# A change to a kernel

A Trainium2 kernel in raw Bass. Each change is traced through the code before it is run; then its result is given, and at the end why.

## The inputs

From the reference program:

~~~python
D_MODEL = 1024
BATCH = 1
SEQ = 128
DEPTH = 2
DEC_BATCH = 1
DEC_SEQ = 256
PAST_LEN = 128
GRID_W = 64
HEAD_DIM = 64
NA_HEADS = 8
NA_WIN_R = 8
NA_WIN_C = 16
NA_QC = 16
NA_KC = NA_QC + NA_WIN_C
GQA_HEADS = 8
GQA_KV_HEADS = 2
QKV_WIDTH = 3 * NA_HEADS * HEAD_DIM + (GQA_HEADS + 2 * GQA_KV_HEADS) * HEAD_DIM
ATTN_OUT_WIDTH = (NA_HEADS + GQA_HEADS) * HEAD_DIM
ROPE_BASE = 10000.0
Q_BLOCK = 128
SGU_CHUNK = 128
SGU_GROUPS = 8
SGU_WIDTH = 2 * D_MODEL
FFN_HIDDEN = 2816
N_MOD = 9
N_ATTN_LAYERS = (DEPTH + 1) // 2
N_SGU_LAYERS = DEPTH // 2
EPS = 1e-6
NEG_INF = -1e30
kernel_name = 'hybrid_na_gqa_gmlp_diffusion_step'
~~~

The reference program's inputs, by name, type and shape:

~~~text
x_prompt: float32 [1, 128, 1024]
x_sample: float32 [1, 256, 1024]
cache_na_k: float32 [1, 1, 128, 8, 64]
cache_na_v: float32 [1, 1, 128, 8, 64]
cache_gqa_k: float32 [1, 1, 128, 2, 64]
cache_gqa_v: float32 [1, 1, 128, 2, 64]
c: float32 [1, 1024]
c_ctx: float32 [1024]
norm_g: float32 [2, 3, 1024]
mod_w: float32 [2, 1024, 9216]
mod_b: float32 [2, 9216]
ffn1_w_gu: float32 [2, 1024, 5632]
ffn1_w_down: float32 [2, 2816, 1024]
ffn2_w_gu: float32 [2, 1024, 5632]
ffn2_w_down: float32 [2, 2816, 1024]
attn_w_in: float32 [1, 1024, 2304]
attn_w_out: float32 [1, 1024, 1024]
na_q_g: float32 [1, 64]
na_k_g: float32 [1, 64]
na_rpb: float32 [1, 8, 15, 31]
gqa_q_g: float32 [1, 64]
gqa_k_g: float32 [1, 64]
sgu_w_in: float32 [1, 1024, 4096]
sgu_v_g: float32 [1, 2048]
sgu_w_s: float32 [1, 8, 128, 128]
sgu_b_s: float32 [1, 8, 128]
sgu_w_out: float32 [1, 2048, 1024]
~~~

## The kernel

This version passes the check below. Parts that the changes do not touch are left out, as marked.

~~~python
from contextlib import ExitStack
import numpy as np
import concourse.bass as bass
from concourse import mybir
ALU = mybir.AluOpType
ACT = mybir.ActivationFunctionType
AX = mybir.AxisListType
F32 = mybir.dt.float32
F32R = mybir.dt.float32r
P = 128
D = 1024
KD = D // P
NCTX, NLAT = 128, 256
T = NCTX + NLAT
TT = T // P
CTX, LAT = slice(0, NCTX), slice(NCTX, T)
DEPTH = 2
F = 2816
GU = F // 256
KF = F // P
NMOD = 9
HD = 64
NH = 8
KVW = 128
GRID = 64
ROWS = NLAT // GRID
SW = 2 * D
KS = SW // P
NG = 8
EPS = 1e-6
PW = 2048
MB = 256
NMB = NMOD * D // MB
MOD_FIRST = 2 * D // MB
TOEP = 2 * GRID - 1
NDR = 15
BANDC = 31
ORDER = (4, 5, 6, 7, 0, 1, 2, 3)
Q_F = (0, 46, 79, 136)
Q_IN0, Q_OUT0 = 33, 42
Q_V, Q_U, Q_OUT1 = 112, 120, 128
Q_END = 169
MOD_AT = (8, 32, 52)
MOD_DN = 9
MOD_M = 28
SPARE = T
def outs_until(block):
    sizes = [MOD_FIRST] + [1] * GU + [MOD_DN, 4] + ([1] * GU + [MOD_DN]) * 2
    n = have = 0
    while have < block:
        have += sizes[n]
        n += 1
    return n
def build(nc, t_in, t_out, toep_dram):
    (x_prompt, x_sample, ck_na, cv_na, ck_g, cv_g, c, c_ctx, norm_g, mod_w, mod_b, w_gu1, w_dn1, w_gu2, w_dn2,
     w_attn, w_o, na_q_g, na_k_g, na_rpb, g_q_g, g_k_g, w_sgu, v_g, w_s, b_s, w_sgo, rope, mask, consts) = t_in
    y_p, y_s, o_nak, o_nav, o_gk, o_gv = t_out
    ctx = ExitStack()
    with ctx:
        def sb(name, shape, dt=F32, scope=ctx):
            return scope.enter_context(nc.sbuf_tensor(name, shape, dt))
        def sem(name):
            return ctx.enter_context(nc.semaphore(name))
# ... lines 64 to 68 left out
        tmp = sb("tmp", [P, 4, T])
        with ExitStack() as s:
            macc = sb("macc", [P, 2, 2, MB], scope=s)
        sq = sb("sq", [P, 2, T])
# ... lines 73 to 132 left out
        act_hi = sb("act_hi", [P, KF, T], F32R)
        act_lo = sb("act_lo", [P, KF, T], F32R)
        ps = ctx.enter_context(nc.psum_tensor("ps", [P, 8, 512], F32))
# ... lines 136 to 143 left out
        msum_done = sem("msum_done")
        mod_done = sem("mod_done")
# ... lines 146 to 203 left out
        wsT_done = sem("wsT_done")
# ... lines 205 to 213 left out
        stored = sem("stored")
        block = ctx.enter_context(nc.Block())
        dve_steps = [0]
        def gu_src(w_gu, layer, g0, i, up):
            v = w_gu[layer].rearrange("(k p) n -> p k n", p=P)
            return v[:, :, bass.ds(F * up + 256 * (g0 + i), 256)]
        def dn_src(w, j0, i):
            v = w.rearrange("(j c p) n -> p j c n", c=2, p=P)
            return v[:, bass.ds(j0 + 2 * i, 1), :, :]
        def col_src(w, g):
            return w.rearrange("(k p) n -> p k n", p=P)[:, :, 256 * g:256 * g + 256]
        FFN = [(w_gu1, w_dn1, 0), (w_gu2, w_dn2, 0), (w_gu1, w_dn1, 1), (w_gu2, w_dn2, 1)]
        def loop_pairs(f, eng, pair, straight=1, first=0):
            block = (lambda g: MOD_AT[f] + g) if f < 3 else (lambda g: None)
            for g in range(first, straight):
                pair(g, 0, block(g))
            its = (GU - straight) // 2
            with eng.Fori(0, its) as i:
                pair(straight, 2 * i, block(straight))
                pair(straight + 1, 2 * i, block(straight + 1))
            for g in range(straight + 2 * its, GU):
                pair(g, 0, block(g))
        def panels_after_first(n, step, eng):
            its = (n - 2) // 2
            with eng.Fori(0, its) as i:
                step(1, i)
                step(2, i)
            for j in range(1 + 2 * its, n - 1):
                step(j, 0)
        def hsq_view(w):
            return tmp[:, 0:2, :].rearrange("p a t -> p (a t)")[:, 0:TT * w].rearrange("p (a w) -> p a w", a=TT)
        def rot_view():
            return tmp[:, 0:2, :].rearrange("p a t -> p (a t)")[:, 0:(NH + 2) * HD].rearrange("p (h d) -> p h d", d=HD)
        def tr_groups():
            return ([(qT_na[:, n, :], T) for n in range(4)] + [(kT_na[:, n, :], T + P) for n in range(4)]
                    + [(qT_g[:, n, :], T) for n in range(4)] + [(kT_g[:, :], T + P)])
        @block.sync
        def _(sp):
            def panel(q0, i, src, shape):
                if q0 >= 2:
                    sp.wait_ge(lo_done, q0 + 2 * i - 1)
                dst = raw[q0 % 2][:, :].rearrange(shape[0], **shape[1])
                sp.dma_start(dst, src).then_inc(raw_in[q0 % 2], 16)
            KN = ("p (k n) -> p k n", dict(k=KD))
            JCN = ("p (j c n) -> p j c n", dict(j=1, c=2))
            def mod_block(b0, ii):
                if b0 >= MOD_FIRST + 2:
                    sp.wait_ge(macc_done, b0 + ii - MOD_FIRST - 1)
                elif b0 >= 2:
                    sp.wait_ge(mod_pe, b0 - 1)
                layer = b0 // NMB
                v = mod_w[layer].rearrange("(k p) n -> p k n", p=P)
                sp.dma_start(mraw[b0 % 2][:, :, :], v[:, :, bass.ds(MB * (b0 - NMB * layer + ii), MB)]) \
                    .then_inc(mraw_in[b0 % 2], 16)
            def for_panels(n, step, eng):
                its = (n - 2) // 2
                with eng.Fori(0, its) as i:
                    step(1, i)
                    step(2, i)
                for j in range(1 + 2 * its, n):
                    step(j, 0)
            def down(q0, w, n, block=None):
                def step(j0, i):
                    panel(q0 + j0, i, dn_src(w, j0, i), JCN)
                    if block is not None and j0 < MOD_DN:
                        mod_block(block + j0, 2 * i)
                step(0, 0)
                for_panels(n, step, sp)
            def gate_up(f):
                w_gu, _, layer = FFN[f]
                def pair(g0, ii, b):
                    panel(Q_F[f] + 2 * g0, ii, gu_src(w_gu, layer, g0, ii, 0), KN)
                    panel(Q_F[f] + 2 * g0 + 1, ii, gu_src(w_gu, layer, g0, ii, 1), KN)
                    if b is not None:
                        mod_block(b, ii)
                loop_pairs(f, sp, pair, straight=4 if f == 1 else 1, first=1 if f == 0 else 0)
            sp.dma_start(vec[0:8, 0, :], c_ctx.rearrange("(k p) -> k p", p=P)).then_inc(c_in, 16)
            sp.dma_start(vec[8:16, 0, :], c.rearrange("b (k p) -> (b k) p", p=P)).then_inc(c_in, 16)
            sp.dma_start(ident[:, :], consts[0]).then_inc(const_in, 16)
            mod_block(0, 0)
            mod_block(1, 0)
            sp.dma_start(x_tok[:, 0, :], x_prompt[0]).then_inc(x_in, 16)
            sp.dma_start(x_tok[:, 1:3, :], x_sample[0].rearrange("(a p) n -> p a n", p=P)).then_inc(x_in, 16)
            for layer in range(DEPTH):
                sp.dma_start(vec[0:NMOD * KD, 1 + layer, :], mod_b[layer].rearrange("(m p) -> m p", p=P)).then_inc(vec_in, 16)
            sp.dma_start(vec[0:DEPTH * 3 * KD, 3, :], norm_g.rearrange("l j (k p) -> (l j k) p", p=P)).then_inc(vec_in, 16)
            sp.dma_start(vec[0:KS, 4, :], v_g[0].rearrange("(k p) -> k p", p=P)).then_inc(vec_in, 16)
            for b in range(2, MOD_FIRST):
                mod_block(b, 0)
            panel(0, 0, gu_src(w_gu1, 0, 0, 0, 0), KN)
            panel(1, 0, gu_src(w_gu1, 0, 0, 0, 1), KN)
            mod_block(MOD_FIRST, 0)
            sp.wait_ge(zero_set, 1)
            sp.dma_start(toep[:, GRID - 16:GRID - 16 + BANDC], na_rpb[0].rearrange("h r c -> (h r) c")) \
# ... lines 308 to 317 left out
            sp.wait_ge(toep_in, 16)
            sp.dma_start(toep_dram, toep[:, :]).then_inc(toep_out, 16)
            sp.wait_ge(toep_out, 16)
            for r in range(ROWS):
                for hh in range(NH):
                    src = bass.AP(toep_dram.tensor, (NDR * hh + 7 - r) * TOEP, [[1, GRID], [TOEP, ROWS], [1, GRID]])
                    dst = bias[GRID * (r % 2):GRID * (r % 2) + GRID, r // 2, hh, :].rearrange("p (a b) -> p a b", a=ROWS)
                    sp.dma_start(dst, src).then_inc(bias_in, 16)
            gate_up(0)
            down(Q_F[0] + 2 * GU, w_dn1[0], GU, MOD_AT[0] + GU)
            for g in range(9):
                panel(Q_IN0 + g, 0, col_src(w_attn[0], g), KN)
                if 3 <= g < 7:
                    mod_block(MOD_M + g - 3, 0)
            down(Q_OUT0, w_o[0], KD // 2)
            sp.wait_ge(qkv_dve, 9)
            sp.wait_ge(qkv_act, 3)
            sp.dma_start(o_nak[0, 0], k_na[:, 0, :, :]).then_inc(stored, 16)
            sp.dma_start(o_nav[0, 0].rearrange("s h d -> s (h d)"), v_na[:, 0, :]).then_inc(stored, 16)
            sp.dma_start(o_gk[0, 0], qk_g[:, 0, NH:NH + 2, :]).then_inc(stored, 16)
            sp.dma_start(o_gv[0, 0].rearrange("s h d -> s (h d)"), vg_[:, 0, :]).then_inc(stored, 16)
            gate_up(1)
            down(Q_F[1] + 2 * GU, w_dn2[0], GU, MOD_AT[1] + GU)
            gate_up(2)
            down(Q_F[2] + 2 * GU, w_dn1[1], GU, MOD_AT[2] + GU)
            for g in range(8):
                panel(Q_V + g, 0, col_src(w_sgu[0], 8 + g), KN)
                if g == 1:
                    sp.wait_ge(pe_done, Q_V)
                    sp.dma_start(ws_row[:, :, :], w_s[0].rearrange("g t s -> t g s")).then_inc(ws_in, 16)
                    sp.dma_start(bsb[:, :, :], b_s[0].rearrange("(o g) t -> o g t", o=1).to_broadcast([P, NG, P])) \
                        .then_inc(ws_in, 16)
            for g in range(8):
                panel(Q_U + g, 0, col_src(w_sgu[0], g), KN)
            down(Q_OUT1, w_sgo[0], KS // 2)
            gate_up(3)
            down(Q_F[3] + 2 * GU, w_dn2[1], GU)
            for half in (1, 0):
                cols = slice(512 * half, 512 * half + 512)
                sp.wait_ge(y_done, 4 if half else 8)
                sp.dma_start(y_p[0][:, cols], y_tok[:, 0, cols]).then_inc(stored, 16)
                sp.dma_start(y_s[0].rearrange("(a p) n -> p a n", p=P)[:, :, cols], y_tok[:, 1:3, cols]).then_inc(stored, 16)
            sp.wait_ge(stored, 16 * 8)
        @block.gpsimd
        def _(pool):
            nc.gpsimd.memset(ones[:, :], 1.0).then_inc(ones_set, 1)
            nc.gpsimd.memset(mhalf[:, :], -0.5).then_inc(ones_set, 1)
            nc.gpsimd.memset(toep[:, :], 0.0).then_inc(zero_set, 1)
            def norm(n):
                for k in range(1, KD - 1):
                    pool.wait_ge(sq_done, KD * n + k + 1)
                    if k == 1:
                        if n:
                            pool.wait_ge(stat_done, n)
                        nc.gpsimd.tensor_tensor(sqsum[:, :], sq[:, 0, :], sq[:, 1, :], ALU.add).then_inc(acc_done, 1)
                    else:
                        pool.wait_ge(acc_done, 6 * n + k - 1)
                        nc.gpsimd.tensor_tensor(sqsum[:, :], sqsum[:, :], sq[:, k % 2, :], ALU.add).then_inc(acc_done, 1)
                pool.wait_ge(ms_done, n + 1)
                nc.gpsimd.tensor_tensor(rs[:, :], ms[:, :], mhalf[:, 0:TT], ALU.pow).then_inc(rs_done, 1)
# ... lines 378 to 397 left out
        def _(act):
            steps = [0]
            def split(q0, i):
                if q0 >= Q_END:
                    return
                act.wait_ge(raw_in[q0 % 2], 16 * (q0 // 2 + 1 + i))
                if q0 >= 2:
                    act.wait_ge(pe_done, q0 + 2 * i - 1)
                nc.scalar.activation(w_hi[q0 % 2][:, :], raw[q0 % 2][:, :], ACT.Copy).then_inc(hi_done, 1)
            def squares(n):
                for k, m in enumerate(ORDER):
                    act.wait_ge(h_done, KD * n + k + 1)
                    if k >= 2:
                        act.wait_ge(acc_done, 6 * n + max(1, k - 2))
                    elif n:
                        act.wait_ge(stat_done, n)
                    nc.scalar.activation(sq[:, k % 2, :], h[:, m, :], ACT.Square).then_inc(sq_done, 1)
            def make_x(n, j):
                layer, seg = j
                base = (layer * NMOD + 3 * seg) * KD
                act.wait_ge(mvec, n + 1)
                for k in range(KD):
                    act.wait_ge(t_done, KD * n + k + 1)
                    for cond, cols in ((0, CTX), (1, LAT)):
                        last = nc.scalar.activation(tmp[:, k % 4, cols], tmp[:, k % 4, cols], ACT.Identity,
                                                    bias=modT[:, base + k, cond:cond + 1], scale=aT[:, k, cond:cond + 1])
                    last.then_inc(xm_done, 1)
                    act.wait_ge(xm_done, KD * n + k + 1)
                    nc.scalar.activation(x_hi[:, k, :], tmp[:, k % 4, :], ACT.Copy).then_inc(xh_done, 1)
            def ffn(f):
                q = Q_F[f]
                def pair(g0, i, b):
                    done = PAIRS[f] + g0 + i
                    act.wait_ge(pe_done, q + 2 * g0 + 1 + 2 * i)
                    if PAIRS[f] + g0:
                        act.wait_ge(actl_done, done)
                    nc.scalar.activation(tmp[:, 0:2, :], ps[:, 0:2, 0:T], ACT.Silu).then_inc(silu_done, 1)
                    split(q + 2 * g0 + 2, i)
                    act.wait_ge(mul_done, done + 1)
                    nc.scalar.activation(act_hi[:, bass.ds(2 * g0 + 2 * i, 2), :], tmp[:, 0:2, :], ACT.Copy) \
                        .then_inc(acth_done, 1)
                    split(q + 2 * g0 + 3, i)
                loop_pairs(f, act, pair)
            def down(q0, n):
                split(q0 + 2, 0)
                panels_after_first(n, lambda j0, i: split(q0 + j0 + 2, i), act)
            act.wait_ge(c_pe, 1)
            nc.scalar.activation(cT[:, :, :].rearrange("p k c -> p c k"),
                                 ps[:, 0, 0:16].rearrange("p (c k) -> p c k", c=2), ACT.Silu).then_inc(c_done, 1)
            squares(0)
            split(0, 0)
            split(1, 0)
            make_x(0, (0, 0))
            act.wait_ge(toep_out, 16)
            ffn(0)
            down(Q_F[0] + 2 * GU, GU)
            squares(1)
            make_x(1, (0, 1))
            split(Q_IN0 + 1, 0)
            for g in range(9):
                act.wait_ge(pe_done, Q_IN0 + g + 1)
                if g in (4, 5, 8):
# ... lines 460 to 463 left out
                    last.then_inc(qkv_act, 1)
                if g not in (4, 5):
                    m = g if g < 4 else g - 2
                    w = 256 if g < 8 else 128
# ... lines 468 to 477 left out
            def softmax(b):
                n = NCTX if b % 3 == 0 else T
                act.wait_ge(nmax_done, b + 1)
                if b >= 3:
                    act.wait_ge(pT_pe, b - 2)
                nc.scalar.activation(prob[:, b % 3, 0:n], ps[:, b % 3, 0:n], ACT.Exp, bias=nmax[:, b % 3:b % 3 + 1],
                                     accum_out=rsum[:, b % 3:b % 3 + 1]).then_inc(exp_done, 1)
            def put_pT(b):
                hh, kind = divmod(b, 3)
                act.wait_ge(pT_pe, b + 1)
                if hh >= 2 and kind == 0:
                    act.wait_ge(o_pe, hh - 1)
                if kind == 0:
                    nc.scalar.activation(pT_ctx[:, hh % 2, :], ps[:, 3 + b % 3, 0:P], ACT.Copy).then_inc(pT_done, 1)
                else:
                    nc.scalar.activation(pT_lat[:, hh % 2, :, P * (kind - 1):P * kind],
                                         ps[:, 3 + b % 3, 0:T].rearrange("p (k q) -> p k q", k=3), ACT.Copy) \
                        .then_inc(pT_done, 1)
            def o_hi(pair):
                act.wait_ge(o_pe, 2 * pair + 2)
                nc.scalar.activation(x_hi[:, pair, :], ps[:, 6 + pair % 2, 0:T], ACT.Copy).then_inc(oh_done, 1)
# ... lines 499 to 521 left out
            for g in range(2):
                act.wait_ge(ws_pe, g + 1)
                nc.scalar.activation(wsT[:, 4 * g:4 * g + 4, :], ps[:, 4 + g, :].rearrange("p (g t) -> p g t", g=4), ACT.Copy) \
                    .then_inc(wsT_done, 1)
            for g in range(8):
                act.wait_ge(pe_done, Q_V + g + 1)
# ... lines 528 to 538 left out
            for g in range(8):
# ... lines 540 to 544 left out
                act.wait_ge(mul_done, done + 1)
                nc.scalar.activation(act_hi[:, 2 * g:2 * g + 2, :], tmp[:, 0:2, :], ACT.Copy).then_inc(acth_done, 1)
                split(Q_U + g + 2, 0)
            down(Q_OUT1, KS // 2)
# ... lines 549 to 558 left out
        def _(dve):
            def link(ins):
                dve_steps[0] += 1
                ins.then_inc(dve_self, 1)
                dve.wait_ge(dve_self, dve_steps[0])
            def split(q0, i):
                if q0 >= Q_END:
                    return
                dve.wait_ge(hi_done, q0 + 2 * i + 1)
                nc.vector.tensor_tensor(w_lo[q0 % 2][:, :], raw[q0 % 2][:, :], w_hi[q0 % 2][:, :].bitcast(F32),
                                        ALU.subtract).then_inc(lo_done, 1)
            def mod_sum(b0, ii):
                m = b0 - MOD_FIRST
                dve.wait_ge(mraw_in[b0 % 2], 16 * (b0 // 2 + 1) + 8 * ii)
                if m >= 2:
                    dve.wait_ge(msum_done, m + ii - 1)
                for k in range(KD):
                    for cond in range(2):
                        acc = macc[:, b0 % 2, cond, :]
                        w, cc = mraw[b0 % 2][:, k, :], cT[:, k, cond:cond + 1]
                        if k == 0:
                            last = nc.vector.tensor_scalar(acc, w, cc, None, ALU.mult)
                        else:
                            dve.wait_ge(mchain, 15 * m + 15 * ii + 2 * k + cond - 1)
                            last = nc.vector.scalar_tensor_tensor(acc, w, cc, acc, ALU.mult, ALU.add)
                        if (k, cond) != (KD - 1, 1):
                            last.then_inc(mchain, 1)
                last.then_inc(macc_done, 1)
            def mod_out(b0, ii, n, src, wait):
                dve.wait_ge(*wait)
                nc.vector.tensor_tensor(modT[:, bass.ds(2 * b0 + 2 * ii, 2 * n), :], src.rearrange("p (a c) -> p a c", c=2),
                                        mbT[:, bass.ds(2 * b0 + 2 * ii, 2 * n), None].to_broadcast([P, 2 * n, 2]), ALU.add) \
                    .then_inc(mod_done, 1)
            def vectors(n, j):
                layer, seg = j
                base = (layer * NMOD + 3 * seg) * KD
                dve.wait_ge(mod_done, outs_until((base + 2 * KD) // 2))
                if n:
                    dve.wait_ge(xm_done, KD * n)
                nc.vector.scalar_tensor_tensor(
                    aT[:, :, :], modT[:, base + KD:base + 2 * KD, :], 1.0,
                    ngT[:, (layer * 3 + seg) * KD:(layer * 3 + seg + 1) * KD, None].to_broadcast([P, KD, 2]),
                    ALU.add, ALU.mult).then_inc(mvec, 1)
            def gate(n, j, w):
                layer, seg = j
                base = (layer * NMOD + 3 * seg + 2) * KD
                dve.wait_ge(mod_done, outs_until((base + KD) // 2))
                link(nc.vector.tensor_scalar(gT[:, :, :], modT[:, base:base + KD, :], w, None, ALU.mult))
            def make_x(n, bank5=5):
                dve.wait_ge(stat_done, n + 1)
                nc.vector.tensor_scalar(ms[:, :], ps[:, 4, 0:TT], 1.0 / D, EPS, ALU.mult, ALU.add).then_inc(ms_done, 1)
                dve.wait_ge(rs_done, n + 1)
                nc.vector.tensor_tensor(sqsum[:, :].rearrange("p (a q) -> p a q", a=TT),
                                        ident[:, None, :].to_broadcast([P, TT, P]),
                                        rs[:, :, None].to_broadcast([P, TT, P]), ALU.mult).then_inc(diag_done, 1)
                dve.wait_ge(rb_done, n + 1)
                def t_of(k):
                    if k >= 4:
                        dve.wait_ge(xh_done, KD * n + k - 3)
                    nc.vector.tensor_tensor(tmp[:, k % 4, :], h[:, k, :], ps[:, 5, 0:T], ALU.mult).then_inc(t_done, 1)
                t_of(0)
                t_of(1)
                for k in range(KD):
                    dve.wait_ge(xh_done, KD * n + k + 1)
                    nc.vector.tensor_tensor(x_lo[:, k, :], tmp[:, k % 4, :], x_hi[:, k, :].bitcast(F32), ALU.subtract) \
                        .then_inc(x_done, 1)
                    if k + 2 < KD:
                        t_of(k + 2)
            def ffn(f):
                q = Q_F[f]
                def pair(g0, ii, b):
                    done = PAIRS[f] + g0 + ii
                    if b is not None:
                        mod_sum(b, ii)
                    split(q + 2 * g0 + 2, ii)
                    dve.wait_ge(pe_done, q + 2 * g0 + 2 + 2 * ii)
                    dve.wait_ge(silu_done, done + 1)
                    nc.vector.tensor_tensor(tmp[:, 0:2, :], ps[:, 2:4, 0:T], tmp[:, 0:2, :], ALU.mult).then_inc(mul_done, 1)
                    dve.wait_ge(acth_done, done + 1)
                    nc.vector.tensor_tensor(act_lo[:, bass.ds(2 * g0 + 2 * ii, 2), :], tmp[:, 0:2, :],
                                            act_hi[:, bass.ds(2 * g0 + 2 * ii, 2), :].bitcast(F32), ALU.subtract) \
                        .then_inc(actl_done, 1)
                    split(q + 2 * g0 + 3, ii)
                    if b is not None:
                        mod_out(b, ii, 1, ps[:, 6 + b % 2, 0:4], (msum_done, b + ii - MOD_FIRST + 1))
                loop_pairs(f, dve, pair)
            def down(q0, n, idx, j, w, block=None):
                def step(j0, i):
                    split(q0 + j0 + 2, i)
                    if block is not None and j0 < MOD_DN:
                        mod_sum(block + j0, 2 * i)
                step(0, 0)
                panels_after_first(n, step, dve)
                gate(idx, j, w)
                for k, m in enumerate(ORDER):
                    dve.wait_ge(out_done, KD * idx + k + 1)
                    for cond, cols in ((0, CTX), (1, LAT)):
                        last = nc.vector.scalar_tensor_tensor(h[:, m, cols], ps[:, m, cols], gT[:, m, cond:cond + 1],
                                                              h[:, m, cols], ALU.mult, ALU.add)
                    last.then_inc(h_done, 1)
                    if m == 5 and block is not None:
                        mod_out(block, 0, MOD_DN, ps[:, 5, SPARE:SPARE + 4 * MOD_DN],
                                (msum_done, block + MOD_DN - MOD_FIRST))
            dve.wait_ge(vecT_pe, 1)
            for layer in range(DEPTH):
                nc.vector.tensor_copy(mbT[:, layer * 72:layer * 72 + 72], ps[:, 1, 128 * layer:128 * layer + 72])
            nc.vector.tensor_copy(ngT[:, :], ps[:, 1, 256:256 + 48])
            nc.vector.tensor_copy(vgT[:, :], ps[:, 1, 384:384 + KS]).then_inc(vecT_done, 1)
            dve.wait_ge(vecT_done, 1)
            for k, m in enumerate(ORDER):
                dve.wait_ge(xT_pe, k + 1)
                nc.vector.tensor_copy(h[:, m, :], ps[:, 2 + k % 4, 0:T]).then_inc(h_done, 1)
            mod_out(0, 0, MOD_FIRST, ps[:, 6, 0:4 * MOD_FIRST], (mod_pe, MOD_FIRST))
            vectors(0, (0, 0))
            split(0, 0)
            split(1, 0)
            make_x(0)
            ffn(0)
            dve.wait_ge(tab_in, 16 * 11)
            for n in (0, 2):
                link(nc.vector.tensor_scalar(gain[:, n, :], gain[:, n, :], HD ** -0.5, None, ALU.mult))
            down(Q_F[0] + 2 * GU, GU, 0, (0, 0), 0.5, MOD_AT[0] + GU)
            vectors(1, (0, 1))
            make_x(1)
            split(Q_IN0 + 1, 0)
            for g in range(9):
                if g not in (4, 5):
                    m = g if g < 4 else g - 2
                    nh = 4 if g < 8 else 2
                    w = nh * HD
                    dve.wait_ge(hsq_done, m + 1)
# ... lines 690 to 738 left out
            def top(b):
                n = NCTX if b % 3 == 0 else T
                dve.wait_ge(s_pe, b + 1)
                if b >= 3:
                    dve.wait_ge(exp_done, b - 2)
                nc.vector.tensor_reduce(nmax[:, b % 3:b % 3 + 1], ps[:, b % 3, 0:n], AX.X, ALU.max, negate=True) \
                    .then_inc(nmax_done, 1)
            def normalise(b):
                n = NCTX if b % 3 == 0 else T
                dve.wait_ge(exp_done, b + 1)
                link(nc.vector.reciprocal(rinv[:, b % 3:b % 3 + 1], rsum[:, b % 3:b % 3 + 1]))
                nc.vector.tensor_scalar(prob[:, b % 3, 0:n], prob[:, b % 3, 0:n], rinv[:, b % 3:b % 3 + 1], None,
                                        ALU.mult).then_inc(prob_done, 1)
            def o_lo(pair):
                dve.wait_ge(oh_done, pair + 1)
                nc.vector.tensor_tensor(x_lo[:, pair, :], ps[:, 6 + pair % 2, 0:T], x_hi[:, pair, :].bitcast(F32),
                                        ALU.subtract).then_inc(ol_done, 1)
            for b in range(48 + 1):
                if b < 48:
                    top(b)
                if b >= 1:
                    normalise(b - 1)
                if b >= 12 and (b - 12) % 6 == 0:
                    o_lo((b - 12) // 6)
            o_lo(7)
            down(Q_OUT0, KD // 2, 1, (0, 1), 1.0)
            vectors(2, (0, 2))
            make_x(2)
            split(Q_F[1] + 1, 0)
            ffn(1)
            down(Q_F[1] + 2 * GU, GU, 2, (0, 2), 0.5, MOD_AT[1] + GU)
            vectors(3, (1, 0))
            make_x(3)
            split(Q_F[2] + 1, 0)
            ffn(2)
            down(Q_F[2] + 2 * GU, GU, 3, (1, 0), 0.5, MOD_AT[2] + GU)
            vectors(4, (1, 1))
            make_x(4)
            split(Q_V + 1, 0)
            for g in range(8):
                split(Q_V + g + 2, 0)
            dve.wait_ge(vss_done, 8)
            link(nc.vector.tensor_reduce(ms[:, :], vss[:, :, :], AX.X, ALU.add))
            nc.vector.tensor_scalar(ms[:, :], ms[:, :], 1.0 / SW, EPS, ALU.mult, ALU.add).then_inc(vms_done, 1)
            dve.wait_ge(vrs_done, 1)
            dve.wait_ge(wsT_done, 2)
            for t in range(TT):
                last = nc.vector.tensor_scalar(wsn[:, t, :, :], wsT[:, :, :], rs[:, t:t + 1], None, ALU.mult)
            last.then_inc(wsn_done, 1)
            dve.wait_ge(ws_in, 32)
            for d in range(KS):
                dve.wait_ge(sv_pe, d + 1)
                nc.vector.scalar_tensor_tensor(svb[:, d, :].rearrange("p (a t) -> p a t", a=TT),
                                               ps[:, d % 8, 0:T].rearrange("p (a t) -> p a t", a=TT), vgT[:, d:d + 1],
                                               bsb[:, d // 2, None, :].to_broadcast([P, TT, P]), ALU.mult, ALU.add) \
                    .then_inc(sv_done, 1)
            dve.wait_ge(sv_done, KS)
            for g in range(8):
                done = UPAIR + g
# ... lines 798 to 800 left out
                dve.wait_ge(acth_done, done + 1)
                nc.vector.tensor_tensor(act_lo[:, 2 * g:2 * g + 2, :], tmp[:, 0:2, :],
                                        act_hi[:, 2 * g:2 * g + 2, :].bitcast(F32), ALU.subtract).then_inc(actl_done, 1)
                split(Q_U + g + 2, 0)
            down(Q_OUT1, KS // 2, 4, (1, 1), 1.0)
            vectors(5, (1, 2))
            make_x(5)
            split(Q_F[3] + 1, 0)
            ffn(3)
            down(Q_F[3] + 2 * GU, GU, 5, (1, 2), 0.5)
        @block.tensor
        def _(pe):
            mm = nc.tensor.matmul
            def three(out, w, cols, xs, start, stop):
                mm(out, w[0][:, cols], xs[0], start=start, stop=False)
                mm(out, w[0][:, cols], xs[1], start=False, stop=False)
                return mm(out, w[1][:, cols], xs[0], start=False, stop=stop)
            def slot(q0):
                return w_hi[q0 % 2], w_lo[q0 % 2]
            def mod_mm(b):
                pe.wait_ge(mraw_in[b % 2], 16 * (b // 2 + 1))
                for a in range(2):
                    for k in range(KD):
                        last = mm(ps[:, 6, 4 * b + 2 * a:4 * b + 2 * a + 2], mraw[b % 2][:, k, P * a:P * a + P], cT[:, k, :],
                                  start=(k == 0), stop=(k == KD - 1))
                last.then_inc(mod_pe, 1)
            def mod_psum(b0, ii, bank, col, alone):
                pe.wait_ge(macc_done, b0 + ii - MOD_FIRST + 1)
                for a in range(2):
                    for cond in range(2):
                        last = mm(ps[:, bank, bass.ds(col + 2 * a + cond, 1)], macc[:, b0 % 2, cond, P * a:P * a + P],
                                  ones[:, 0:1], start=alone, stop=True, skip_group_check=not alone)
                last.then_inc(msum_done, 1)
            def feature_major(q0, i, bank, first_x=None):
                pe.wait_ge(lo_done, q0 + 2 * i + 1)
                for a in range(2):
                    for k in range(KD):
                        if first_x is not None and a == 0:
                            pe.wait_ge(x_done, first_x + k + 1)
                        last = three(ps[:, bank + a, 0:T], slot(q0), slice(256 * k + P * a, 256 * k + P * a + P),
                                     (x_hi[:, k, :], x_lo[:, k, :]), k == 0, k == KD - 1)
                last.then_inc(pe_done, 1)
# ... lines 843 to 856 left out
            def norm(n, last_sq_bank=None):
                pe.wait_ge(acc_done, 6 * n + 6)
                pe.wait_ge(sq_done, KD * n + KD)
                for t in range(TT):
                    tok = slice(P * t, P * t + P)
                    mm(ps[:, 4, t:t + 1], sqsum[:, tok], ones[:, 0:1], start=True, stop=False)
                    last = mm(ps[:, 4, t:t + 1], sq[:, 1, tok], ones[:, 0:1], start=False, stop=True)
                last.then_inc(stat_done, 1)
                pe.wait_ge(diag_done, n + 1)
                mm(ps[:, 5, 0:T], ones[:, :], sqsum[:, :], start=True, stop=True).then_inc(rb_done, 1)
            def ffn(f, n):
                q = Q_F[f]
                def pair(g0, ii, b):
                    done = PAIRS[f] + g0 + ii
                    first = g0 == 0
                    if not first:
                        pe.wait_ge(silu_done, done)
                    feature_major(q + 2 * g0, ii, 0, KD * n if first else None)
                    if not first:
                        pe.wait_ge(mul_done, done)
                    feature_major(q + 2 * g0 + 1, ii, 2)
                    if b is not None:
                        if g0 >= 2:
                            pe.wait_ge(mod_done, outs_until(b - 1) + ii)
                        mod_psum(b, ii, 6 + b % 2, 0, True)
                loop_pairs(f, pe, pair)
            def down(q0, n, idx, hi, lo, ready=None, block=None):
                def panel(j0, i, first=False, final=False):
                    pe.wait_ge(lo_done, q0 + j0 + 2 * i + 1)
                    if ready is not None and (first or final):
                        ready(pe, first)
                    for k, m in enumerate(ORDER):
                        if first and k == 4 and ready is not None:
                            ready(pe, None)
                        for c in range(2):
                            kk = slice(2 * j0 + c, 2 * j0 + c + 1) if isinstance(i, int) else bass.ds(2 * j0 + c + 4 * i, 1)
                            last = three(ps[:, m, 0:T], slot(q0 + j0), slice(1024 * c + P * m, 1024 * c + P * m + P),
                                         (hi[:, kk, :], lo[:, kk, :]), first and c == 0, final and c == 1)
                        if final:
                            last.then_inc(out_done, 1)
                    if not final:
                        last.then_inc(pe_done, 1)
                        if block is not None and 1 <= j0 <= MOD_DN:
                            mod_psum(block + j0 - 1, 2 * i, 5, SPARE + 4 * (j0 - 1) + 8 * i, False)
                    else:
                        pe.wait_ge(out_done, KD * idx + KD)
                        pe.sem_inc(pe_done, 1)
                panel(0, 0, first=True)
                panels_after_first(n, panel, pe)
                panel(n - 1, 0, final=True)
            def ready_ffn(f):
                def waits(eng, first):
                    if first:
                        eng.wait_ge(actl_done, PAIRS[f] + GU - 1)
                        if f < 3:
                            eng.wait_ge(mod_done, outs_until(MOD_AT[f] + GU))
                    elif first is None:
                        eng.wait_ge(mul_done, PAIRS[f] + GU)
                    else:
                        eng.wait_ge(actl_done, PAIRS[f] + GU)
                return waits
            pe.wait_ge(const_in, 16)
# ... lines 919 to 929 left out
                    last = nc.tensor.transpose(ps[:, 2 + k % 4, P * t:P * t + P], x_tok[:, t, P * m:P * m + P], ident[:, :])
                last.then_inc(xT_pe, 1)
            pe.wait_ge(ones_set, 2)
            pe.wait_ge(c_done, 1)
            for b in range(MOD_FIRST):
                mod_mm(b)
            pe.wait_ge(h_done, KD)
            norm(0)
            ffn(0, 0)
            down(Q_F[0] + 2 * GU, GU, 0, act_hi, act_lo, ready_ffn(0), MOD_AT[0] + GU)
            norm(1)
            for g in range(9):
                if g >= 2:
                    pe.wait_ge(qkv_dve, g - 1)
                    if g - 2 >= 4:
                        pe.wait_ge(qkv_act, min(g - 5, 2))
                token_major(Q_IN0 + g, 0, QBANK[g % 2], KD if g == 0 else None)
                if 4 <= g < 8:
                    mod_psum(MOD_M + g - 4, 0, 4, 4 * (g - 4), True)
            pe.wait_ge(qkv_dve, 9)
            pe.wait_ge(qkv_act, 3)
# ... lines 951 to 954 left out
            for g, (src, n, cache) in enumerate(groups):
                if g >= 8:
                    pe.wait_ge((tr_act, tr_dve)[g % 2], (g - 8) // 2 + 1)
                for t in range(TT):
                    last = nc.tensor.transpose(ps[:, g % 8, P * t:P * t + P],
                                               src[:, t, 2 * n:2 * n + 2, :].rearrange("p h d -> p (h d)"), ident[:, :])
                if cache is not None:
                    last = nc.tensor.transpose(ps[:, g % 8, T:T + P], cache, ident[:, :])
                last.then_inc(tr_pe, 1)
# ... lines 964 to 966 left out
            def scores(b):
# ... lines 968 to 976 left out
                if kind == 0:
                    mm(ps[:, b % 3, 0:P], qT[rows, 0:P], kT[rows, 0:P], start=True, stop=True).then_inc(s_pe, 1)
                else:
                    na = hh < NH
# ... lines 981 to 984 left out
            def p_transposes(b):
                pe.wait_ge(prob_done, b + 1)
                if b >= 3:
                    pe.wait_ge(pT_done, b - 2)
                for k in range(1 if b % 3 == 0 else 3):
                    last = nc.tensor.transpose(ps[:, 3 + b % 3, P * k:P * k + P], prob[:, b % 3, P * k:P * k + P], ident[:, :])
                last.then_inc(pT_pe, 1)
            def values(hh):
# ... lines 993 to 999 left out
                else:
                    kv = (hh - NH) // 4
                    v, cache, cols = vg_, vc_g, slice(HD * kv, HD * kv + HD)
                mm(out[:, 0:P], v[:, 0, cols], pT_ctx[:, hh % 2, :], start=True, stop=True)
                mm(out[:, P:T], v[:, 1, cols], pT_lat[:, hh % 2, 0, :], start=True, stop=False)
                mm(out[:, P:T], v[:, 2, cols], pT_lat[:, hh % 2, 1, :], start=False, stop=False)
                mm(out[:, P:T], cache[:, cols], pT_lat[:, hh % 2, 2, :], start=False, stop=True).then_inc(o_pe, 1)
            for b in range(48 + 4):
                if b < 48:
                    scores(b)
                if 2 <= b < 50:
                    p_transposes(b - 2)
                if b >= 6 and b % 3 == 0:
                    values(b // 3 - 2)
            def ready_attn(eng, first):
                if first:
                    eng.wait_ge(ol_done, 8)
            down(Q_OUT0, KD // 2, 1, x_hi, x_lo, ready_attn)
            norm(2)
            ffn(1, 2)
            down(Q_F[1] + 2 * GU, GU, 2, act_hi, act_lo, ready_ffn(1), MOD_AT[1] + GU)
            norm(3)
            ffn(2, 3)
            down(Q_F[2] + 2 * GU, GU, 3, act_hi, act_lo, ready_ffn(2), MOD_AT[2] + GU)
            norm(4)
            for g in range(8):
                if g >= 2:
                    pe.wait_ge(gelu_v, g - 1)
                token_major(Q_V + g, 0, QBANK[g % 2], KD * 4 if g == 0 else None)
                if g == 0:
                    pe.wait_ge(ws_in, 32)
                    for a in range(2):
                        if a:
                            pe.wait_ge(x_done, KD * 5)
                        for n in range(4):
                            last = nc.tensor.transpose(ps[:, 4 + a, P * n:P * n + P], ws_row[:, 4 * a + n, :], ident[:, :])
                        last.then_inc(ws_pe, 1)
            pe.wait_ge(gelu_v, 8)
            pe.wait_ge(wsn_done, 1)
            for d in range(KS):
                if d >= 8:
                    pe.wait_ge(sv_done, d - 7)
                for t in range(TT):
                    last = mm(ps[:, d % 8, P * t:P * t + P], v_tok[:, t, P * d:P * d + P], wsn[:, t, d // 2, :],
                              start=True, stop=True)
                last.then_inc(sv_pe, 1)
            pe.wait_ge(sv_done, KS)
            for g in range(8):
                if g >= 2:
                    pe.wait_ge(silu_done, UPAIR + g - 1)
                feature_major(Q_U + g, 0, 2 * (g % 2))
            def ready_sgu(eng, first):
                if first:
                    eng.wait_ge(actl_done, UPAIR + 7)
                elif first is None:
                    eng.wait_ge(silu_done, UPAIR + 8)
                else:
                    eng.wait_ge(actl_done, UPAIR + 8)
            down(Q_OUT1, KS // 2, 4, act_hi, act_lo, ready_sgu)
            norm(5)
            ffn(3, 5)
            down(Q_F[3] + 2 * GU, GU, 5, act_hi, act_lo, ready_ffn(3))
            for k, m in enumerate(ORDER):
                pe.wait_ge(h_done, KD * 6 + k + 1)
# ... lines 1064 to 1066 left out
PAIRS = (0, GU, 2 * GU, 3 * GU + 8)
UPAIR = 3 * GU
QBANK = ((0, 1, 2), (3, 6, 7))
_NAMES = ['x_prompt', 'x_sample', 'cache_na_k', 'cache_na_v', 'cache_gqa_k', 'cache_gqa_v', 'c', 'c_ctx', 'norm_g', 'mod_w',
          'mod_b', 'ffn1_w_gu', 'ffn1_w_down', 'ffn2_w_gu', 'ffn2_w_down', 'attn_w_in', 'attn_w_out', 'na_q_g', 'na_k_g',
          'na_rpb', 'gqa_q_g', 'gqa_k_g', 'sgu_w_in', 'sgu_v_g', 'sgu_w_s', 'sgu_b_s', 'sgu_w_out']
_OUTS = [(1, NCTX, D), (1, NLAT, D), (1, 1, NCTX, NH, HD), (1, 1, NCTX, NH, HD), (1, 1, NCTX, 2, HD), (1, 1, NCTX, 2, HD)]
# ... lines 1074 to 1093 left out
def kernel(**inputs):
# ... lines 1095 to 1100 left out
    ins = [nc.dram_tensor(n, a.shape, F32, kind="ExternalInput").ap() for n, a in arrays.items()]
    outs = [nc.dram_tensor(f"out_{i}", s, F32, kind="ExternalOutput").ap() for i, s in enumerate(_OUTS)]
    toep = nc.dram_tensor("toep_scratch", (NH * NDR, TOEP), F32, kind="Internal").ap()
# ... lines 1104 to 1107 left out
~~~

## The check

Each version is built for the chip and then run in the instruction-level simulator with its race detector on. The run must end, and the outputs must be finite and agree with the reference within bounds. A version can fail by a data race, a semaphore race, a deadlock, NaN or inf, wrong values, a read of memory that it has not written, or a refusal by the build. The simulator fills memory that was never written with NaN and refuses most reads of bytes that still belong to an earlier tile.

## Change 1, to the kernel above

~~~diff
--- before.py
+++ after.py
@@ -40,12 +40,13 @@
 Q_IN0, Q_OUT0 = 33, 42
 Q_V, Q_U, Q_OUT1 = 112, 120, 128
 Q_END = 169
-MOD_AT = (8, 32, 52)
-MOD_DN = 9
+MOD_AT = (8, 32, 48)
+MOD_DN = (9, 5, 5)
 MOD_M = 28
+MOD_V = 64
 SPARE = T
 def outs_until(block):
-    sizes = [MOD_FIRST] + [1] * GU + [MOD_DN, 4] + ([1] * GU + [MOD_DN]) * 2
+    sizes = [MOD_FIRST] + [1] * GU + [MOD_DN[0], 4] + [1] * GU + [MOD_DN[1]] + [1] * GU + [MOD_DN[2]] + [8]
     n = have = 0
     while have < block:
         have += sizes[n]
@@ -233,13 +234,16 @@
                 pair(straight + 1, 2 * i, block(straight + 1))
             for g in range(straight + 2 * its, GU):
                 pair(g, 0, block(g))
-        def panels_after_first(n, step, eng):
-            its = (n - 2) // 2
-            with eng.Fori(0, its) as i:
-                step(1, i)
-                step(2, i)
-            for j in range(1 + 2 * its, n - 1):
-                step(j, 0)
+        def steps_beside_blocks(eng, first, blocks, end, step):
+            for lo, hi, beside in ((first, first + blocks, True), (first + blocks, end, False)):
+                its = (hi - lo) // 2
+                if its > 1:
+                    with eng.Fori(0, its) as i:
+                        step(lo, i, beside)
+                        step(lo + 1, i, beside)
+                    lo += 2 * its
+                for j in range(lo, hi):
+                    step(j, 0, beside)
         def hsq_view(w):
             return tmp[:, 0:2, :].rearrange("p a t -> p (a t)")[:, 0:TT * w].rearrange("p (a w) -> p a w", a=TT)
         def rot_view():
@@ -265,20 +269,14 @@
                 v = mod_w[layer].rearrange("(k p) n -> p k n", p=P)
                 sp.dma_start(mraw[b0 % 2][:, :, :], v[:, :, bass.ds(MB * (b0 - NMB * layer + ii), MB)]) \
                     .then_inc(mraw_in[b0 % 2], 16)
-            def for_panels(n, step, eng):
-                its = (n - 2) // 2
-                with eng.Fori(0, its) as i:
-                    step(1, i)
-                    step(2, i)
-                for j in range(1 + 2 * its, n):
-                    step(j, 0)
-            def down(q0, w, n, block=None):
-                def step(j0, i):
+            def down(q0, w, n, block=0, blocks=0):
+                def step(j0, i, beside):
                     panel(q0 + j0, i, dn_src(w, j0, i), JCN)
-                    if block is not None and j0 < MOD_DN:
-                        mod_block(block + j0, 2 * i)
-                step(0, 0)
-                for_panels(n, step, sp)
+                    if beside:
+                        mod_block(block + j0 - 2, 2 * i)
+                step(0, 0, False)
+                step(1, 0, False)
+                steps_beside_blocks(sp, 2, blocks, n, step)
             def gate_up(f):
                 w_gu, _, layer = FFN[f]
                 def pair(g0, ii, b):
@@ -324,11 +322,11 @@
                     dst = bias[GRID * (r % 2):GRID * (r % 2) + GRID, r // 2, hh, :].rearrange("p (a b) -> p a b", a=ROWS)
                     sp.dma_start(dst, src).then_inc(bias_in, 16)
             gate_up(0)
-            down(Q_F[0] + 2 * GU, w_dn1[0], GU, MOD_AT[0] + GU)
+            down(Q_F[0] + 2 * GU, w_dn1[0], GU, MOD_AT[0] + GU, MOD_DN[0])
             for g in range(9):
                 panel(Q_IN0 + g, 0, col_src(w_attn[0], g), KN)
-                if 3 <= g < 7:
-                    mod_block(MOD_M + g - 3, 0)
+                if 5 <= g:
+                    mod_block(MOD_M + g - 5, 0)
             down(Q_OUT0, w_o[0], KD // 2)
             sp.wait_ge(qkv_dve, 9)
             sp.wait_ge(qkv_act, 3)
@@ -337,11 +335,13 @@
             sp.dma_start(o_gk[0, 0], qk_g[:, 0, NH:NH + 2, :]).then_inc(stored, 16)
             sp.dma_start(o_gv[0, 0].rearrange("s h d -> s (h d)"), vg_[:, 0, :]).then_inc(stored, 16)
             gate_up(1)
-            down(Q_F[1] + 2 * GU, w_dn2[0], GU, MOD_AT[1] + GU)
+            down(Q_F[1] + 2 * GU, w_dn2[0], GU, MOD_AT[1] + GU, MOD_DN[1])
             gate_up(2)
-            down(Q_F[2] + 2 * GU, w_dn1[1], GU, MOD_AT[2] + GU)
+            down(Q_F[2] + 2 * GU, w_dn1[1], GU, MOD_AT[2] + GU, MOD_DN[2])
             for g in range(8):
                 panel(Q_V + g, 0, col_src(w_sgu[0], 8 + g), KN)
+                if g >= 2:
+                    mod_block(MOD_V + g - 2, 0)
                 if g == 1:
                     sp.wait_ge(pe_done, Q_V)
                     sp.dma_start(ws_row[:, :, :], w_s[0].rearrange("g t s -> t g s")).then_inc(ws_in, 16)
@@ -349,6 +349,8 @@
                         .then_inc(ws_in, 16)
             for g in range(8):
                 panel(Q_U + g, 0, col_src(w_sgu[0], g), KN)
+                if g < 2:
+                    mod_block(MOD_V + 6 + g, 0)
             down(Q_OUT1, w_sgo[0], KS // 2)
             gate_up(3)
             down(Q_F[3] + 2 * GU, w_dn2[1], GU)
@@ -439,8 +441,7 @@
                     split(q + 2 * g0 + 3, i)
                 loop_pairs(f, act, pair)
             def down(q0, n):
-                split(q0 + 2, 0)
-                panels_after_first(n, lambda j0, i: split(q0 + j0 + 2, i), act)
+                steps_beside_blocks(act, 0, 0, min(n - 1, Q_END - 2 - q0), lambda j0, i, beside: split(q0 + j0 + 2, i))
             act.wait_ge(c_pe, 1)
             nc.scalar.activation(cT[:, :, :].rearrange("p k c -> p c k"),
                                  ps[:, 0, 0:16].rearrange("p (c k) -> p c k", c=2), ACT.Silu).then_inc(c_done, 1)
@@ -642,13 +643,12 @@
                     if b is not None:
                         mod_out(b, ii, 1, ps[:, 6 + b % 2, 0:4], (msum_done, b + ii - MOD_FIRST + 1))
                 loop_pairs(f, dve, pair)
-            def down(q0, n, idx, j, w, block=None):
-                def step(j0, i):
+            def down(q0, n, idx, j, w, block=0, blocks=0):
+                def step(j0, i, beside):
                     split(q0 + j0 + 2, i)
-                    if block is not None and j0 < MOD_DN:
+                    if beside:
                         mod_sum(block + j0, 2 * i)
-                step(0, 0)
-                panels_after_first(n, step, dve)
+                steps_beside_blocks(dve, 0, blocks, min(n - 1, Q_END - 2 - q0), step)
                 gate(idx, j, w)
                 for k, m in enumerate(ORDER):
                     dve.wait_ge(out_done, KD * idx + k + 1)
@@ -656,9 +656,9 @@
                         last = nc.vector.scalar_tensor_tensor(h[:, m, cols], ps[:, m, cols], gT[:, m, cond:cond + 1],
                                                               h[:, m, cols], ALU.mult, ALU.add)
                     last.then_inc(h_done, 1)
-                    if m == 5 and block is not None:
-                        mod_out(block, 0, MOD_DN, ps[:, 5, SPARE:SPARE + 4 * MOD_DN],
-                                (msum_done, block + MOD_DN - MOD_FIRST))
+                    if m == 5 and blocks:
+                        mod_out(block, 0, blocks, ps[:, 5, SPARE:SPARE + 4 * blocks],
+                                (msum_done, block + blocks - MOD_FIRST))
             dve.wait_ge(vecT_pe, 1)
             for layer in range(DEPTH):
                 nc.vector.tensor_copy(mbT[:, layer * 72:layer * 72 + 72], ps[:, 1, 128 * layer:128 * layer + 72])
@@ -677,7 +677,7 @@
             dve.wait_ge(tab_in, 16 * 11)
             for n in (0, 2):
                 link(nc.vector.tensor_scalar(gain[:, n, :], gain[:, n, :], HD ** -0.5, None, ALU.mult))
-            down(Q_F[0] + 2 * GU, GU, 0, (0, 0), 0.5, MOD_AT[0] + GU)
+            down(Q_F[0] + 2 * GU, GU, 0, (0, 0), 0.5, MOD_AT[0] + GU, MOD_DN[0])
             vectors(1, (0, 1))
             make_x(1)
             split(Q_IN0 + 1, 0)
@@ -766,17 +766,18 @@
             make_x(2)
             split(Q_F[1] + 1, 0)
             ffn(1)
-            down(Q_F[1] + 2 * GU, GU, 2, (0, 2), 0.5, MOD_AT[1] + GU)
+            down(Q_F[1] + 2 * GU, GU, 2, (0, 2), 0.5, MOD_AT[1] + GU, MOD_DN[1])
             vectors(3, (1, 0))
             make_x(3)
             split(Q_F[2] + 1, 0)
             ffn(2)
-            down(Q_F[2] + 2 * GU, GU, 3, (1, 0), 0.5, MOD_AT[2] + GU)
+            down(Q_F[2] + 2 * GU, GU, 3, (1, 0), 0.5, MOD_AT[2] + GU, MOD_DN[2])
             vectors(4, (1, 1))
             make_x(4)
             split(Q_V + 1, 0)
             for g in range(8):
                 split(Q_V + g + 2, 0)
+                mod_sum(MOD_V + g, 0)
             dve.wait_ge(vss_done, 8)
             link(nc.vector.tensor_reduce(ms[:, :], vss[:, :, :], AX.X, ALU.add))
             nc.vector.tensor_scalar(ms[:, :], ms[:, :], 1.0 / SW, EPS, ALU.mult, ALU.add).then_inc(vms_done, 1)
@@ -785,6 +786,7 @@
             for t in range(TT):
                 last = nc.vector.tensor_scalar(wsn[:, t, :, :], wsT[:, :, :], rs[:, t:t + 1], None, ALU.mult)
             last.then_inc(wsn_done, 1)
+            mod_out(MOD_V, 0, 8, ps[:, 4, 0:32], (msum_done, MOD_V + 8 - MOD_FIRST))
             dve.wait_ge(ws_in, 32)
             for d in range(KS):
                 dve.wait_ge(sv_pe, d + 1)
@@ -880,8 +882,8 @@
                             pe.wait_ge(mod_done, outs_until(b - 1) + ii)
                         mod_psum(b, ii, 6 + b % 2, 0, True)
                 loop_pairs(f, pe, pair)
-            def down(q0, n, idx, hi, lo, ready=None, block=None):
-                def panel(j0, i, first=False, final=False):
+            def down(q0, n, idx, hi, lo, ready=None, block=0, blocks=0):
+                def panel(j0, i, beside=False, first=False, final=False):
                     pe.wait_ge(lo_done, q0 + j0 + 2 * i + 1)
                     if ready is not None and (first or final):
                         ready(pe, first)
@@ -896,13 +898,13 @@
                             last.then_inc(out_done, 1)
                     if not final:
                         last.then_inc(pe_done, 1)
-                        if block is not None and 1 <= j0 <= MOD_DN:
+                        if beside:
                             mod_psum(block + j0 - 1, 2 * i, 5, SPARE + 4 * (j0 - 1) + 8 * i, False)
                     else:
                         pe.wait_ge(out_done, KD * idx + KD)
                         pe.sem_inc(pe_done, 1)
                 panel(0, 0, first=True)
-                panels_after_first(n, panel, pe)
+                steps_beside_blocks(pe, 1, blocks, n - 1, panel)
                 panel(n - 1, 0, final=True)
             def ready_ffn(f):
                 def waits(eng, first):
@@ -936,7 +938,7 @@
             pe.wait_ge(h_done, KD)
             norm(0)
             ffn(0, 0)
-            down(Q_F[0] + 2 * GU, GU, 0, act_hi, act_lo, ready_ffn(0), MOD_AT[0] + GU)
+            down(Q_F[0] + 2 * GU, GU, 0, act_hi, act_lo, ready_ffn(0), MOD_AT[0] + GU, MOD_DN[0])
             norm(1)
             for g in range(9):
                 if g >= 2:
@@ -1017,10 +1019,10 @@
             down(Q_OUT0, KD // 2, 1, x_hi, x_lo, ready_attn)
             norm(2)
             ffn(1, 2)
-            down(Q_F[1] + 2 * GU, GU, 2, act_hi, act_lo, ready_ffn(1), MOD_AT[1] + GU)
+            down(Q_F[1] + 2 * GU, GU, 2, act_hi, act_lo, ready_ffn(1), MOD_AT[1] + GU, MOD_DN[1])
             norm(3)
             ffn(2, 3)
-            down(Q_F[2] + 2 * GU, GU, 3, act_hi, act_lo, ready_ffn(2), MOD_AT[2] + GU)
+            down(Q_F[2] + 2 * GU, GU, 3, act_hi, act_lo, ready_ffn(2), MOD_AT[2] + GU, MOD_DN[2])
             norm(4)
             for g in range(8):
                 if g >= 2:
@@ -1034,9 +1036,17 @@
                         for n in range(4):
                             last = nc.tensor.transpose(ps[:, 4 + a, P * n:P * n + P], ws_row[:, 4 * a + n, :], ident[:, :])
                         last.then_inc(ws_pe, 1)
+                if g >= 2:
+                    if g == 2:
+                        pe.wait_ge(wsT_done, 1)
+                    mod_psum(MOD_V + g - 2, 0, 4, 4 * (g - 2), True)
+            for b in (6, 7):
+                mod_psum(MOD_V + b, 0, 4, 4 * b, True)
             pe.wait_ge(gelu_v, 8)
             pe.wait_ge(wsn_done, 1)
             for d in range(KS):
+                if d == 4:
+                    pe.wait_ge(mod_done, outs_until(DEPTH * NMB))
                 if d >= 8:
                     pe.wait_ge(sv_done, d - 7)
                 for t in range(TT):
~~~

### Trace

**Step 1. The hunks.**
- Constants: `MOD_AT[2]` 52→48, `MOD_DN` (9,5,5), `MOD_V` 64, new `sizes` for `mod_done`.
- `steps_beside_blocks` replaces both panel loops.
- SP `down`: `mod_block(block + j0 - 2)` from panel 2 (`mraw`, `mraw_in`, `macc_done`).
- SP call sites: `blocks` passed; blocks 28..31 move to g=5..8; blocks 64..69 in the V loop, 70, 71 in the U loop.
- ACT `down`: new loop, bound `min(n - 1, Q_END - 2 - q0)`.
- DVE `down`: same bound; `mod_sum`, `mod_out` with `blocks` (bank 5).
- DVE SGU: `mod_sum(64 + g)`; `mod_out` from `ps[:, 4, 0:32]`.
- PE `down` and call sites: `beside`.
- PE SGU: `mod_psum` into bank 4, waits on `wsT_done`, `mod_done`.

**Step 2. Block numbering.** NMB = 9·1024/256 = 36, so 72 blocks. The runs are 0–7, 8–18, 19–27, 28–31, 32–42, 43–47, 48–58, 59–63, 64–71: contiguous. `sizes` sums to 8+11+9+4+11+5+11+5+8 = 72 in 38 entries. The layer boundary at 36 stays under `straight=4` for f=1. `mraw_in` counts depend only on per-parity order, which stays ascending.

**Step 3. Is `modT` read before written?**
- `gate(2,(0,2))`: base 64, blocks below 36; written in ffn(1).
- `vectors(3,(1,0))`: base 72, below 44; `mod_out(43..47)` precedes it.
- `gate(3,(1,0))`: below 48; written.
- `vectors(4,(1,1))`: base 96, below 56; ffn(2) gives 48–58.
- `gate(4,(1,1))`: below 60; down f=2 gives 59–63.
- `vectors(5,(1,2))`: base 120, below 68, so `outs_until(68)`=38, the new `mod_out`, which precedes it on DVE.
- `ready_ffn(2)`: `outs_until(59)`=36, the last pair.
- PE pair, f=2, g0=2 in the loop: `outs_until(49) + ii` = 26+ii; entries 26–36 have size 1, so the count is linear. All are covered.

**Step 4. Loop shapes.** SP, f=0: (2,11) its=4, panels 2–9 looped, 10 static; blocks 19–27. f=1: (2,7) its=2, panels 2–5, 6 static; (7,11) its=2. With n=4: panels 2,3 static. n=8: (2,8) its=3. DVE, f=0: (0,9) looped 0–7, 8 static, then 9; splits q0+2..q0+11 as before. f=3: q0=158, min(10,9)=9, last split 168. PE, f=1: (1,6) looped 1–4, 5 static; (6,10) looped; final 10. Column `SPARE + 4*(j0-1) + 8*i` reaches 384+32+4=420 ≤ 512. Slots use `q0 % 2` with i stepping two panels. Every index is produced once.

**Step 5. Down phase: can the later block load deadlock?** For f=1 (q0=101, block 43): SP issues panel 103, waiting `lo_done` ≥ 102 (split 101, done in ffn), then block 43, waiting `macc_done` ≥ 34 (`mod_sum(41)`). DVE: split 103 needs `pe_done` ≥ 102 through ACT, then `mod_sum(43)` needs `msum_done` ≥ 34. PE: panel 102, then `mod_psum(43)`. SP's panel 104 waits for split 102 only, so SP leads. Last trip: block 47 beside panel 107 on SP, after split 107 on DVE, after panel 106 on PE. For f=0 block 27 goes beside panel 32 on SP, after split 32 on DVE, after panel 31 on PE, then final panel 32. No cycle forms.

**Step 6. QKV phase.** The DVE lines with `mod_sum(28..31)` (690–738) are left out. SP now issues block 28 after panel 38, 29 after 39, 30 after 40, 31 after 41. PE runs `mod_psum(28)` after panel 37, and so on to `mod_psum(31)` after panel 40. Does panel 41's load depend on `mod_sum(31)`? It waits `lo_done` ≥ 40, split 39. In the passing order, SP issued block 31 after panel 39, and block 30 waited for `mod_sum(28)`. On the printed lines PE needs split 38 only after `mod_psum(28)`; the printed offsets match those of step 5 (block b0+j beside panel q+2 on SP, after panel q+1 on PE with q=36), which suit a DVE order split(q+2), `mod_sum`. A cycle would need `mod_sum(28+j)` before split(36+j) on DVE; no printed line shows that. Left open.

**Step 7. V phase, progress.** SP: panel 114 (`lo_done` ≥ 113), block 64 (`macc_done` ≥ 55, `mod_sum(62)`), through panel 119 with block 69, 120 with 70, 121 with 71 (`lo_done` ≥ 120, `macc_done` ≥ 62). DVE g: split 114+g, then `mod_sum(64+g)`, waiting `msum_done` ≥ 55+g, i.e. `mod_psum(62+g)`. PE issues `mod_psum(64)` after `token_major(114)`, needing `macc_done` ≥ 57 from DVE g=0. DVE g=2: split 116 needs `pe_done` ≥ 115, then `mod_psum(64)`: available. DVE g=7: split 121 needs panel 119 done; `mod_sum(71)` needs `mod_psum(69)`, issued at PE g=7. PE then does 70 and 71. ACT's splits up to 121 (528–538 left out) were already required by DVE at this point. The chain closes.

**Step 8. Bank 4.** Who uses it before `mod_psum(64)`? The g=0 transposes fill it and ACT copies it out, incrementing `wsT_done`; `pe.wait_ge(wsT_done, 1)` orders the overwrite. QBANK uses banks 0–3, 6, 7, never 4. ACT's second copy reads bank 5, a different bank. Each matmul has `start=True, stop=True` on one column; the Trainium skill, PSUM — Partial Sum Buffer, states that such a start clears written-bits and keeps data, so columns 0–31 survive. `mod_out` waits `msum_done` ≥ 64, the increment on block 71's last matmul; the Trainium skill, TensorE: Matmul & The Clock Gate, states matmuls finish in program order. The next write, d=4, waits `mod_done` ≥ 38. DVE's `mod_out` precedes its own sv loop and needs nothing from PE's d loop. The bank is ordered at both ends.

**Step 9. `macc` lifetime.** `macc` is allocated in a scope that closes at once: `with ExitStack() as s: macc = sb(...)`, then `sq = sb("sq", [P, 2, T])`. So its 4096 bytes per partition are free for `sq` (3072 bytes) and the next 1024 bytes of whatever follows (73–132, left out). Are those bytes in use during the V phase?
- Before: `squares(4)` writes `sq`; PE and Pool read it in `norm(4)`. `mod_sum(64)` follows `make_x(4)`, which waited `stat_done` ≥ 5, after `acc_done` and `sq_done`. Ordered. `sqsum` is last read by the matmul behind `rb_done`, also awaited.
- After: `squares(5)` waits `h_done`, far behind `msum_done` ≥ 64.
- During: `vss` shows ACT forms sums of squares of V in lines 528–538, and such an activation needs a main output. If that output is `sq`, it collides with `mod_sum` unordered. The lines are left out. The QKV phase, which has `macc` live, uses `hsq_view` on `tmp`; the V phase had no such constraint before. The same holds for `mraw`, whose allocation is unprinted; `ws_row` and `bsb` load in this phase.

**Step 10. Weighing.** On printed lines counts, coverage and progress close. The riskiest printed new access is `mod_psum` into bank 4, closed by `pe.wait_ge(wsT_done, 1)` and the `mod_done` wait at d=4. Open, on unseen lines: a race on aliased `macc` or `mraw` in the V phase (step 9), then a deadlock in the QKV phase (step 6). The forecast is a pass, with the aliasing as the main doubt.

Verdict before the run: it passes the check (chance of passing: 62 in 100).

### Result

The version passed the check.

## Why change 1 passed

A near version deadlocked:

~~~text
DeadlockException: Deadlock detected!
simulate(): machine quiescent with 41 timeline(s) still parked — deadlock:
  core 0 I-11361: parked on SemWait { wait: SyncWait { sync_type: semaphore, id: 117, ant_name: Some("h_done"), wait_mode: sem_ge_imm, wait_value: Some(49), wait_reg: None }, receive_overhead_ns: 29 }
  core 0 I-11383:
~~~

From that version to this one:

~~~diff
--- before.py
+++ after.py
@@ -442,5 +442,5 @@
                 loop_pairs(f, act, pair)
             def down(q0, n):
-                steps_beside_blocks(act, 0, 0, n - 1, lambda j0, i, beside: split(q0 + j0 + 2, i))
+                steps_beside_blocks(act, 0, 0, min(n - 1, Q_END - 2 - q0), lambda j0, i, beside: split(q0 + j0 + 2, i))
             act.wait_ge(c_pe, 1)
             nc.scalar.activation(cT[:, :, :].rearrange("p k c -> p c k"),
@@ -649,5 +649,5 @@
                     if beside:
                         mod_sum(block + j0, 2 * i)
-                steps_beside_blocks(dve, 0, blocks, n - 1, step)
+                steps_beside_blocks(dve, 0, blocks, min(n - 1, Q_END - 2 - q0), step)
                 gate(idx, j, w)
                 for k, m in enumerate(ORDER):
~~~

The tightest place is the last down phase. `split` skips missing panels with `if q0 >= Q_END: return`, a Python test that sees the static index, not the `Fori` counter. For f=3, q0 = 136 + 22 = 158 and n = 11.

With the near version's end `n - 1` = 10, `its` = 5 and all ten steps lie in the loop with static indices 160 and 161, so the test does not fire. Trip i=4 splits panels 168 and 169. SP loads 158 to 168 only. ACT waits for `raw_in[1]` ≥ 16·(80+1+4) = 1360, while the odd panels 1 to 167 give 84·16 = 1344. DVE's split waits for `hi_done` ≥ 170 and so does not reach `gate` or the `h` updates. `h_done` stays at 48, and PE's `pe.wait_ge(h_done, KD * 6 + k + 1)` asks for 49 at k=0, the value in the message; I-11361 is likely that wait.

The passing kernel's `panels_after_first` looped j=1..8 and ran j=9 statically, where 169 ≥ `Q_END` returned. Here `min(n - 1, Q_END - 2 - q0)` = 9 on ACT and DVE ends at panel 168. The rule comes from the code: a looped wait must name a count that some instruction produces.

The trace in hindsight. Step 4 decided it: "min(10,9)=9, last split 168" is right, though it was recorded without asking what an end of 10 would do inside `Fori`. Steps 2, 3 and 8 count `mod_done` one short. `sizes` has 1+11+2+11+1+11+1+1 = 39 entries, not 38. So `outs_until(68)` and `outs_until(72)` are 39, `outs_until(59)` is 37, `outs_until(49)` is 27, and the size-1 entries of ffn(2) are 27 to 37. The code computes these values itself, and the orderings drawn from them hold. Step 5 pairs block 43 with the wrong panels: for f=1, q0 = 46 + 22 = 68, while 101 belongs to f=2, whose first block is 59. Its offsets from q0 are the same in both calls, so its conclusion stands. Steps 6 and 9, and the ACT splits in step 7, rested on left-out lines. The result settles them for the check: no deadlock in the QKV phase, and no race reported on the bytes of `macc` or `mraw` in the V phase. Behaviour on a chip is not run.

To carry over. When a change alters which steps fall inside a `Fori` and which are unrolled, re-check every Python guard on the step index, since it sees only the static part. Run the last trip of the last call by hand and compare each wait value with the total of increments.
